# A change to a kernel

A Trainium2 kernel in raw Bass. Each change is traced through the code before it is run; then its result is given, and at the end why.

## The inputs

From the reference program:

~~~python
D_MODEL = 1024
BATCH = 1
SEQ = 512
DEPTH = 1
CHUNK = 64
Q_BLOCK = 128
EPS = 1e-6
H_M = 4
W_M = D_MODEL // 2
DH_M = W_M // H_M
CONV_K = 4
H_F = 8
W_F = D_MODEL // 2
DH_F = W_F // H_F
D_FF = (8 * D_MODEL + 3 * 256 - 1) // (3 * 256) * 256
IN_SIZES = (W_M, W_M, W_M, W_M, H_M, H_M, W_F, W_F, W_F, H_F, D_MODEL, D_MODEL)
N_IN = sum(IN_SIZES)
MF_OFF = 4 * W_M + H_M
FF_OFF = 4 * W_M + 2 * H_M + 3 * W_F
kernel_name = "hybrid_mlstm_fox_block"
_drawn_inputs = setup_inputs
def setup_inputs(seed: int = 0) -> dict:
    key = jax.random.key(seed)
    ks = jax.random.split(key, 16)
    def dense(k, shape, fan_in):
        return jax.random.normal(k, shape, jnp.float32) * fan_in ** -0.5
    def gain(k, shape):
        return 1.0 + 0.02 * jax.random.normal(k, shape, jnp.float32)
    x = jax.random.normal(ks[0], (BATCH, SEQ, D_MODEL), jnp.float32)
    norm1_g = gain(ks[1], (DEPTH, D_MODEL))
    w_in = dense(ks[2], (DEPTH, D_MODEL, N_IN), D_MODEL)
    b_in = 0.02 * jax.random.normal(ks[3], (DEPTH, N_IN), jnp.float32)
    b_in = b_in.at[:, MF_OFF:MF_OFF + H_M].add(jnp.linspace(3.0, 6.0, H_M))
    b_in = b_in.at[:, FF_OFF:FF_OFF + H_F].add(jnp.linspace(2.0, 6.0, H_F))
    conv_w = dense(ks[4], (DEPTH, CONV_K, 2 * W_M), CONV_K)
    conv_b = 0.02 * jax.random.normal(ks[5], (DEPTH, 2 * W_M), jnp.float32)
    mlstm_norm_g = gain(ks[6], (DEPTH, W_M))
    w_br_mlstm = dense(ks[7], (DEPTH, W_M, D_MODEL), W_M)
    w_br_fox = dense(ks[8], (DEPTH, W_F, D_MODEL), W_F)
    w_out = dense(ks[9], (DEPTH, D_MODEL, D_MODEL), D_MODEL)
    norm2_g = gain(ks[10], (DEPTH, D_MODEL))
    w_gate = dense(ks[11], (DEPTH, D_MODEL, D_FF), D_MODEL)
    w_up = dense(ks[12], (DEPTH, D_MODEL, D_FF), D_MODEL)
    w_down = dense(ks[13], (DEPTH, D_FF, D_MODEL), D_FF)
    norm_f_g = gain(ks[14], (D_MODEL,))
    return {"x": x, "norm1_g": norm1_g, "w_in": w_in, "b_in": b_in,
            "conv_w": conv_w, "conv_b": conv_b, "mlstm_norm_g": mlstm_norm_g,
            "w_br_mlstm": w_br_mlstm, "w_br_fox": w_br_fox, "w_out": w_out,
            "norm2_g": norm2_g, "w_gate": w_gate, "w_up": w_up, "w_down": w_down,
            "norm_f_g": norm_f_g}
def setup_inputs(seed=0):
    import zlib
    import numpy as np
    out = dict(_drawn_inputs(seed))
    spreads = {}
    factors = {'norm1_g': 4.34,
     'conv_b': 52.859,
     'mlstm_norm_g': 8.0,
     'norm2_g': 4.102,
     'norm_f_g': 8.235}
    for name, (base, spread) in spreads.items():
        noise = np.random.default_rng([zlib.crc32(name.encode()), seed]).standard_normal(out[name].shape)
        drawn = base * np.exp(spread * noise) if base else spread * noise
        out[name] = jnp.asarray(drawn.astype(out[name].dtype))
    for name, factor in factors.items():
        out[name] = (out[name] * factor).astype(out[name].dtype)
    return out
~~~

## The kernel

This version passes the check below. Parts that the changes do not touch are left out, as marked.

~~~python
import numpy as np
import concourse.bass as bass
from concourse import mybir
from contextlib import ExitStack
F32 = mybir.dt.float32
F32R = mybir.dt.float32r
BF16 = mybir.dt.bfloat16
ACT = mybir.ActivationFunctionType
ALU = mybir.AluOpType
AX = mybir.AxisListType
P = 128
D = 1024
SEQ = 512
ROWS = SEQ // P
KD = D // P
HALF = D // 2
H_M, H_F = 4, 8
W_M = W_F = D // 2
DH_M, DH_F = W_M // H_M, W_F // H_F
KB = W_M // P
# ... lines 21 to 24 left out
LANES = H_M + H_F
# ... lines 26 to 35 left out
V_QK, V_MO, V_FQK, V_GM, V_GF = 0, 8, 12, 20, 28
# ... lines 37 to 41 left out
def block_kernel(nc, x, norm1_g, w_in, b_in, conv_w, conv_b, mlstm_norm_g, w_br_mlstm,
# ... lines 43 to 92 left out
    G_BR = len(granules)
# ... lines 94 to 120 left out
    with ctx:
        base = (nc.sbuf_base + 31) // 32 * 32
        def at(name, shape, dtype, offset):
            return nc.alloc_sbuf_tensor_at(name, shape, dtype, offset=base + offset)
        K = 1024
        A = 0
        x_nat = at("x_nat", [P, ROWS, D], F32, A)
        v_m = at("v_m", [P, ROWS, H_M, DH_M + 1], F32, A)
        v_f = at("v_f", [P, ROWS, W_F], F32, A + 8256)
# ... lines 130 to 142 left out
        W = G + 8 * K
        work = [at(f"work{i}", [P, SEQ], F32, W + 2 * K * i) for i in range(6)]
        square_out = at("square_out", [P, SEQ], F32, W + 8 * K)
        R = W + 12 * K
        q_m = at("q_m", [P, H_M, SEQ], F32, R)
        k_m = at("k_m", [P, H_M, SEQ], F32, R + 8 * K)
        q_f = at("q_f", [P, KB, SEQ], F32, R + 16 * K)
        k_f = at("k_f", [P, KB, SEQ], F32, R + 24 * K)
        o_gate = at("o_gate", [P, KB, SEQ], F32, R + 32 * K)
        ymT_hi = at("ymT_hi", [P, KB, SEQ], F32R, R + 40 * K)
        ymT_lo = at("ymT_lo", [P, KB, SEQ], F32R, R + 48 * K)
        yfT_hi = at("yfT_hi", [P, KB, SEQ], F32R, R + 56 * K)
        yfT_lo = at("yfT_lo", [P, KB, SEQ], F32R, R + 64 * K)
        xn = [at(f"xn{i}", [P, D], F32, R + 56 * K + 4 * K * i) for i in range(2)]
        z_pad = at("z_pad", [P, CONV_K - 1 + SEQ], F32, R + 64 * K)
# ... lines 158 to 164 stand in the diff
        upper = at("upper", [P, P], F32, R + 86 * K)
        ones = at("ones", [P, P], F32, R + 86 * K + 512)
        mixT_hi = at("mixT_hi", [P, KD, SEQ], F32R, R)
        mixT_lo = at("mixT_lo", [P, KD, SEQ], F32R, R + 16 * K)
        mix_sum = [at(f"mix_sum{i}", [P, SEQ], F32, R + 72 * K + 2 * K * i) for i in range(2)]
        xn2 = [at(f"xn2{i}", [P, D], F32, R + 40 * K + 4 * K * i) for i in range(2)]
        aT_hi = at("aT_hi", [P, F_BLOCKS, SEQ], F32R, R)
        aT_lo = at("aT_lo", [P, F_BLOCKS, SEQ], F32R, R + 44 * K)
        S = R + 88 * K
# ... lines 174 to 180 left out
        ident = small("ident", [P, P])
        ident_b = small("ident_b", [P, P], BF16)
        mask_b = small("mask_b", [P, P], BF16)
        mask_T = small("mask_T", [P, P], BF16)
        pick = small("pick", [P, LANES], F32R)
# ... lines 186 to 193 left out
        before = small("before", [P, ROWS, H_M])
# ... lines 195 to 199 left out
        neg_max = small("neg_max", [P, 4])
        row_sum = small("row_sum", [P, 4])
        row_inv = small("row_inv", [P, 4])
# ... lines 203 to 208 left out
        psum = [ctx.enter_context(nc.psum_tensor(f"bank{i}", [P, 512], F32)) for i in range(8)]
        def sem(name):
            return ctx.enter_context(nc.semaphore(name))
        x_in = [sem(f"x_in{r}") for r in range(ROWS)]
        gain1_in, vec_in, gbias_in, vbias_in = (sem(n) for n in ("gain1_in", "vec_in", "gbias_in", "vbias_in"))
        first_in = sem("first_in")
        gained, last_half = sem("gained"), sem("last_half")
        gain2_in, gain3_in, xagain_in = sem("gain2_in"), sem("gain3_in"), sem("xagain_in")
        stage_in = [sem(f"stage_in{i}") for i in range(STAGES)]
        hi_split, lo_split, used = sem("hi_split"), sem("lo_split"), sem("granule_used")
        consts = sem("consts")
        vec_T, vec_ready = sem("vec_T"), sem("vec_ready")
        norm = [{n: sem(f"{n}_{i}") for n in ("squared", "summed", "rstd_ready", "xn_ready", "xn_T",
                                              "hT_hi_ready", "hT_lo_ready")} for i in range(3)]
        z_padded, conv_tap, conv_tanh, qk_ready = (sem(n) for n in ("z_padded", "conv_tap", "conv_tanh", "qk_ready"))
        v_ready, v_ones = sem("v_ready"), sem("v_ones")
        fq_ready, fk_ready, mo_tanh, o_ready = (sem(n) for n in ("fq_ready", "fk_ready", "mo_tanh", "o_ready"))
# ... lines 226 to 232 stand in the diff
        y_mT, y_m32, ymT_hi_ready, ymT_lo_ready = (sem(n) for n in ("y_mT", "y_m32", "ymT_hi_ready", "ymT_lo_ready"))
        logits, fox_max, fox_exp, fox_norm, fox_T, fox_pv = (sem(n) for n in ("logits", "fox_max", "fox_exp", "fox_norm", "fox_T", "fox_pv"))
        fox_PT = [sem("fox_PT_even"), sem("fox_PT_odd")]
        yfT_hi_ready, yfT_lo_ready = sem("yfT_hi_ready"), sem("yfT_lo_ready")
        gate_tanh, mix_step, mix_hi_ready, mix_lo_ready = (sem(n) for n in ("gate_tanh", "mix_step", "mix_hi_ready", "mix_lo_ready"))
        row_out, x1_ready = sem("row_out"), sem("x1_ready")
        ffn_tanh, ffn_step, aT_hi_ready, aT_lo_ready = (sem(n) for n in ("ffn_tanh", "ffn_step", "aT_hi_ready", "aT_lo_ready"))
        row_down, x2_ready, stored = sem("row_down"), sem("x2_ready"), sem("stored")
        block = ctx.enter_context(nc.Block())
        def pair(i, j):
            return i * (i + 1) // 2 + j
# ... lines 244 to 262 left out
        def _(sp):
            def load_slot(s):
                for n, (view, src) in enumerate(slots[s][1]):
                    landed = first_in if s == 0 and n == 0 else stage_in[s % STAGES]
                    sp.dma_start(view(stage[s % STAGES][:, :]), src).then_inc(landed, 16)
            def load_rows(r):
                sp.dma_start(x_nat[:, r, :], x_rows[r]).then_inc(x_in[r], 16)
            load_rows(0)
            load_rows(1)
            sp.dma_start(gain_a[:, :], norm1_g.rearrange("(a n) -> a n", a=1).to_broadcast([P, D])).then_inc(gain1_in, 16)
# ... lines 273 to 279 left out
            for row, src in vec_loads:
                n = src.shape[0] // P
                sp.dma_start(vec_raw[row:row + n, :], src.rearrange("(a n) -> a n", n=P)).then_inc(vec_in, 16)
            sp.dma_start(gate_bias[0:2 * H_M, :], b_in[C_MI:C_MI + 2 * H_M].rearrange("(n a) -> n a", a=1)).then_inc(gbias_in, 16)
            sp.dma_start(gate_bias[2 * H_M:2 * H_M + H_F, :], b_in[C_FF:C_FF + H_F].rearrange("(n a) -> n a", a=1)).then_inc(gbias_in, 16)
            for n, c in enumerate((C_MV, C_FV)):
                sp.dma_start(v_bias[:, n, :], b_in[c:c + W_M].rearrange("(a n) -> a n", a=1).to_broadcast([P, W_M])).then_inc(vbias_in, 16)
            for s in range(STAGES, len(slots)):
                if s == 12:
                    sp.wait_ge(v_ready, 2 * ROWS)
                    sp.dma_start(gain_b[:, :], norm2_g.rearrange("(a n) -> a n", a=1).to_broadcast([P, D])).then_inc(gain2_in, 16)
# ... lines 291 to 297 stand in the diff
                load_slot(s)
            for r in range(ROWS - 1):
                sp.wait_ge(norm[2]["xn_ready"], r + 1)
                sp.dma_start(out_rows[r], x1[:, r, :]).then_inc(stored, 16)
            for n, (ready, count) in enumerate(((norm[2]["xn_ready"], ROWS), (last_half, 1))):
                sp.wait_ge(ready, count)
                cols = slice(n * HALF, (n + 1) * HALF)
                sp.dma_start(out_rows[ROWS - 1][:, cols], x1[:, ROWS - 1, cols]).then_inc(stored, 16)
            sp.wait_ge(stored, 16 * (ROWS + 1))
        @block.gpsimd
        def _(pool):
            steps = [0]
            def const(ins):
                ins.then_inc(consts, 1)
                steps[0] += 1
# ... lines 313 to 322 left out
            pool.wait_ge(consts, steps[0])
            for t in (ident, ident_b):
                const(pool.affine_select(out=t[:, :], in_=t[:, :], compare_op=ALU.not_equal, fill=1.0, base=0,
                                         pattern=[[-1, P]], channel_multiplier=1))
            for at_row in (0, LO):
                const(pool.affine_select(out=pick[:, :], in_=pick[:, :].bitcast(F32), compare_op=ALU.not_equal,
                                         fill=1.0, base=-at_row, pattern=[[-1, LANES]], channel_multiplier=1))
                pool.wait_ge(consts, steps[0])
            const(pool.affine_select(out=mask_b[:, :], in_=mask_b[:, :], compare_op=ALU.is_ge, fill=NEG,
                                     base=0, pattern=[[-1, P]], channel_multiplier=1))
            const(pool.affine_select(out=mask_T[:, :], in_=mask_T[:, :], compare_op=ALU.is_ge, fill=-NEG,
# ... lines 334 to 339 stand in the diff
                    if i == 0 and r == 2:
                        pool.wait_ge(hi_split, 1)
                        pool.tensor_tensor(ring(w_lo, 0), staged(0), ring(w_hi, 0).bitcast(F32),
                                           ALU.subtract).then_inc(lo_split, 1)
                    pool.wait_ge(norm[i]["summed"], 2 * (r + 1))
# ... lines 345 to 349 left out
            for i in range(H_M + 1):
                if i >= 1:
                    h = i - 1
                    pool.wait_ge(h_mean, 2 * h + 2)
                    if h >= 1:
                        pool.wait_ge(y_m, h)
                    pool.tensor_tensor(head_rs[:, :], head_ms[:, :], minus_half[:, :],
                                       ALU.pow).then_inc(h_rstd, 1)
                if i < H_M:
# ... lines 359 to 362 left out
                    pool.tensor_tensor(work[2][:, :], work[h % 2][:, :], work[h % 2][:, :],
                                       ALU.mult).then_inc(h_squared, 1)
# ... lines 365 to 367 left out
        def _(act):
            def square(i, src, r, halves):
                for half in halves:
# ... lines 371 to 373 left out
                    act.activation(square_out[:, :], src[:, r, half * HALF:(half + 1) * HALF], ACT.Square,
                                   accum_out=square_sum[:, r, half:half + 1]).then_inc(norm[i]["squared"], 1)
                    count_squares[i] += 1
            count_squares = [0, 0, 0]
            def take_hT_hi(i, r):
                for half in range(2):
                    act.wait_ge(norm[i]["xn_T"], 2 * r + half + 1)
                    bank = norm_bank(i, r, half)
# ... lines 382 to 384 left out
            def split_hi(g):
                if g >= N_GRAN:
                    return
                wait_stage(act, g)
                if g >= RING:
                    act.wait_ge(used, g - RING + 1)
                act.activation(ring(w_hi, g), staged(g), ACT.Copy).then_inc(hi_split, 1)
# ... lines 392 to 409 left out
            for g in range(G_MO):
                if g + AHEAD > N_FIRST:
                    split_hi(g + AHEAD)
                if g in qk_block:
# ... lines 414 to 423 left out
                    act.activation(z_pad[:, CONV_K - 1:], psum[qk_bank(b)][:, :], ACT.Identity,
                                   bias=vec[:, V_QK + b:V_QK + b + 1]).then_inc(z_padded, 1)
                if g == G_MV:
                    conv_tanh_of(7)
                if g == G_GATE + 2:
# ... lines 429 to 431 left out
                    act.activation(softp, softp, ACT.Ln, bias=1.0).then_inc(gate_ln, 1)
                if g == G_MV + 2:
                    act.wait_ge(consts, N_CONSTS)
                    for n, (a, b) in enumerate(ROW_CHUNKS):
                        act.wait_ge(frame_T, n + 1)
                        act.activation(rows_both[0:LANES, a * P:b * P], psum[5 + n][0:LANES, 0:(b - a) * P],
                                       ACT.Copy).then_inc(rows_hi_ready, 1)
                if G_FQK + KB <= g < G_MO:
                    b = g - G_FQK - KB
                    act.wait_ge(used, g + 1)
                    act.activation(k_f[:, b, :], psum[fqk_bank(KB + b)][:, :], ACT.Identity,
                                   bias=vec[:, V_FQK + KB + b:V_FQK + KB + b + 1]).then_inc(fk_ready, 1)
            act.wait_ge(m_step, 2)
            act.activation(m_floor[:, :, :], m_floor[:, :, :], ACT.Exp, scale=-1.0).then_inc(floor_ready, 1)
            def take_ymT_hi(h):
                act.wait_ge(y_m32, h + 1)
                act.activation(ymT_hi[:, h, :], work[4 + h % 2][:, :], ACT.Copy).then_inc(ymT_hi_ready, 1)
            def mo_tanh_of(h):
                act.wait_ge(used, G_MO + h + 1)
                if h >= 1:
                    act.wait_ge(o_ready, h)
                act.activation(mo_half_tanh[:, :], psum[3][:, :], ACT.Tanh, scale=0.5,
                               bias=vec_half[:, V_MO + h:V_MO + h + 1]).then_inc(mo_tanh, 1)
            for h in range(H_M):
# ... lines 456 to 459 left out
                for j in range(ROWS):
                    for q in range(j, ROWS):
                        o = decay_at(j) + (q - j) * P
                        m = stab_masked[h % 2] if q == j else psum[2]
                        act.activation(decay[h % 2][:, o:o + P], m[:, q * P:(q + 1) * P],
                                       ACT.Exp, scale=-1.0,
                                       bias=frame[:, ROWS * q + j, h:h + 1]).then_inc(decay_exp, 1)
                if h >= 2:
                    take_ymT_hi(h - 2)
                split_hi(G_MO + h + AHEAD)
# ... lines 470 to 492 stand in the diff
                act.activation(work[2 + n][:, :], psum[bank][:, :], ACT.Tanh, scale=0.5,
                               bias=vec_half[:, col:col + 1]).then_inc(gate_tanh, 1)
            def first_gate_tanh(n):
                act.wait_ge(used, G_BR + n + 1)
                if n == 0:
# ... lines 498 to 524 stand in the diff
                for n in range(6):
                    if c == 0 and n < 4:
                        continue
                    g = G_BR + 6 * c + n
                    split_hi(g + AHEAD)
                    act.wait_ge(used, g + 1)
# ... lines 531 to 533 left out
                    else:
                        b = 2 * c + n - 4
                        act.wait_ge(mix_step, 3 * b + 3)
                        act.activation(mixT_hi[:, b, :], mix_sum[b % 2][:, :], ACT.Copy, scale=0.5).then_inc(mix_hi_ready, 1)
# ... lines 538 to 585 left out
        def _(dve):
# ... lines 587 to 597 left out
            def take_hT_lo(i, r):
                for half in range(2):
                    dve.wait_ge(norm[i]["hT_hi_ready"], 2 * r + half + 1)
                    bank = norm_bank(i, r, half)
# ... lines 602 to 604 left out
            def split_lo(g):
                if g >= N_GRAN:
                    return
                dve.wait_ge(hi_split, g + 1)
                if g == 1:
                    dve.wait_ge(lo_split, 1)
                if g == G_GATE:
                    n = LANES + H_M
                    dve.tensor_tensor(ring(w_hi, g)[:, :, LO:LO + n], staged(g)[:, :, 0:n],
                                      ring(w_hi, g)[:, :, 0:n].bitcast(F32), ALU.subtract).then_inc(lo_split, 1)
                    return
                dve.tensor_tensor(ring(w_lo, g), staged(g), ring(w_hi, g).bitcast(F32),
                                  ALU.subtract).then_inc(lo_split, 1)
# ... lines 618 to 645 left out
            for g in range(G_MO):
# ... lines 647 to 656 left out
                if g in qk_block:
# ... lines 658 to 666 left out
                    for j in range(1, CONV_K):
                        dve.wait_ge(conv_tap, CONV_K * b + j)
                        c = V_CONVW + 8 * j + b
                        dve.scalar_tensor_tensor(out=u[:, :], in0=z_pad[:, j:j + SEQ], scalar=vec[:, c:c + 1],
                                                 in1=u[:, :], op0=ALU.mult, op1=ALU.add).then_inc(conv_tap, 1)
                if g == G_MV:
                    qk_of(7)
                if g == G_GATE + 2:
# ... lines 675 to 678 left out
                    dve.tensor_scalar(abs_neg, lanes, -1.0, None, ALU.mult).then_inc(gates_ready, 1)
# ... lines 680 to 685 left out
                if g == G_MV:
# ... lines 687 to 700 left out
                    for q in range(1, ROWS):
                        tot = tots[:, q - 1, :]
                        step(dve.tensor_tensor(frame[:, ROWS * q:ROWS * q + q, :],
                                               frame[:, ROWS * (q - 1):ROWS * (q - 1) + q, :],
                                               tots[:, q - 1:q, :].to_broadcast([P, q, LANES]), ALU.add))
                        step(dve.tensor_tensor(before[:, q, :], before[:, q - 1, :], tot[:, 0:H_M], ALU.add))
                    assert n == FRAME_STEPS
                if g == G_MV + 2:
                    for n, (a, b) in enumerate(ROW_CHUNKS):
# ... lines 710 to 715 stand in the diff
                    dve.wait_ge(vbias_in, 32)
                    dve.wait_ge(norm[0]["xn_ready"], ROWS)
                    for r in range(ROWS):
                        if n == 0:
                            dve.tensor_tensor(v_m[:, r, :, 0:DH_M], psum[V_BANKS[0][r]][:, :].rearrange("p (h d) -> p h d", h=H_M),
                                              v_bias[:, 0, :].rearrange("p (h d) -> p h d", h=H_M), ALU.add).then_inc(v_ready, 1)
                        else:
                            dve.tensor_tensor(v_f[:, r, :], psum[V_BANKS[1][r]][:, :], v_bias[:, 1, :], ALU.add).then_inc(v_ready, 1)
                if G_FQK <= g < G_FQK + KB:
                    b = g - G_FQK
                    dve.wait_ge(used, g + 1)
                    dve.tensor_scalar(q_f[:, b, :], psum[fqk_bank(b)][:, :], vec[:, V_FQK + b:V_FQK + b + 1],
                                      DH_F ** -0.5, ALU.add, ALU.mult).then_inc(fq_ready, 1)
                if G_FQK <= g < G_MO:
                    for u in spread_units(g - G_FQK):
                        q, h = u // H_M, u % H_M
                        dve.wait_ge(g_spread, u + 1)
                        dve.reduce_max(m_stab[:, q, h:h + 1], psum[spread_bank(u)][:, 0:(q + 1) * P], AX.X).then_inc(g_max, 1)
# ... lines 734 to 737 left out
            def take_ymT(h):
                dve.wait_ge(y_mT, h + 1)
                dve.wait_ge(o_ready, h + 1)
                if h >= 2:
                    dve.wait_ge(ymT_lo_ready, h - 1)
                dve.tensor_tensor(work[4 + h % 2][:, :], psum[head_T_bank(h)][:, :], o_gate[:, h, :], ALU.mult).then_inc(y_m32, 1)
                dve.wait_ge(ymT_hi_ready, h + 1)
                dve.tensor_tensor(ymT_lo[:, h, :], work[4 + h % 2][:, :], ymT_hi[:, h, :].bitcast(F32),
                                  ALU.subtract).then_inc(ymT_lo_ready, 1)
# ... lines 747 to 755 left out
            def head_mean_square(h):
                dve.wait_ge(h_squared, h + 1)
                if h >= 1:
                    dve.wait_ge(h_rstd, h)
                dve.reduce_sum(head_ms[:, :], work[2][:, :].rearrange("p (q d) -> p q d", q=ROWS), AX.X).then_inc(h_mean, 1)
                dve.wait_ge(h_mean, 2 * h + 1)
                dve.tensor_scalar(head_ms[:, :], head_ms[:, :], 1.0 / DH_M, EPS, ALU.mult, ALU.add).then_inc(h_mean, 1)
# ... lines 763 to 773 left out
            def head_output(h):
# ... lines 775 to 788 left out
                dve.reciprocal(den[:, :], den[:, :]).then_inc(den_step, 1)
                dve.wait_ge(den_step, 5 * h + 5)
                if h >= 2:
                    dve.wait_ge(y_m, h - 1)
                for n in range(2):
                    dve.tensor_tensor(work[h % 2][:, 256 * n:256 * n + 256].rearrange("p (q d) -> p q d", q=2),
                                      pair_tile(n)[:, :, 0:DH_M],
                                      den[:, 2 * n:2 * n + 2].rearrange("p (q a) -> p q a", a=1).to_broadcast([P, 2, DH_M]),
                                      ALU.mult).then_inc(h_m, 1)
            def head_normalise(h):
                dve.wait_ge(h_rstd, h + 1)
                if h >= 1:
                    dve.wait_ge(y_mT, h)
                dve.tensor_tensor(work[3][:, :].rearrange("p (q d) -> p q d", q=ROWS),
                                  work[h % 2][:, :].rearrange("p (q d) -> p q d", q=ROWS),
                                  head_rs[:, :].rearrange("p (q a) -> p q a", a=1).to_broadcast([P, ROWS, DH_M]),
                                  ALU.mult).then_inc(y_m, 1)
            def open_gate(h):
                dve.wait_ge(mo_tanh, h + 1)
                dve.tensor_scalar(o_gate[:, h, :], mo_half_tanh[:, :], 1.0,
                                  vec_half[:, V_NORM + h:V_NORM + h + 1], ALU.add, ALU.mult).then_inc(o_ready, 1)
            for h in range(H_M):
# ... lines 811 to 814 left out
                if h >= 2:
                    take_ymT(h - 2)
                if h >= 1:
                    head_mean_square(h - 1)
                split_lo(G_MO + h + AHEAD)
                if h >= 1:
                    head_normalise(h - 1)
                if h < H_M - 1:
                    open_gate(h)
# ... lines 824 to 878 stand in the diff
                    if c or n >= 4:
                        split_lo(G_BR + 6 * c + n + AHEAD)
                    if n >= 4:
                        j, b = n - 4, 2 * c + n - 4
                        dve.wait_ge(used, G_BR + 6 * c + n + 1)
                        dve.wait_ge(gate_tanh, 4 * c + 4)
                        if b >= 2:
                            dve.wait_ge(mix_lo_ready, b - 1)
# ... lines 887 to 893 stand in the diff
                        dve.scalar_tensor_tensor(out=work[0][:, :], in0=work[4 + j][:, :], scalar=1.0, in1=psum[2 * j + 1][:, :],
                                                 op0=ALU.add, op1=ALU.mult).then_inc(mix_step, 1)
                        dve.wait_ge(mix_step, 3 * b + 2)
                        dve.tensor_tensor(s[:, :], s[:, :], work[0][:, :], ALU.add).then_inc(mix_step, 1)
                        dve.wait_ge(mix_hi_ready, b + 1)
                        dve.scalar_tensor_tensor(out=mixT_lo[:, b, :], in0=s[:, :], scalar=0.5,
                                                 in1=mixT_hi[:, b, :].bitcast(F32), op0=ALU.mult,
# ... lines 901 to 975 left out
        def _(pe):
            freed = {}
            def take(bank, by):
                if bank in freed:
                    pe.wait_ge(*freed[bank])
                freed[bank] = by
# ... lines 982 to 985 left out
            def transpose_rows(i, tiles):
                def one(r):
                    pe.wait_ge(norm[i]["xn_ready"], r + 1)
                    for half in range(2):
                        bank = norm_bank(i, r, half)
# ... lines 991 to 1082 left out
            def spread_row(bank, lane, q, first, last):
                n = (q + 1) * P
                cols = slice(pair(q, 0) * P, pair(q, 0) * P + n)
                both = pick[:, lane:lane + 1].to_broadcast([P, P])
                pe.matmul(psum[bank][:, 0:n], both, rows_both[:, cols], start=first, stop=False)
                return pe.matmul(psum[bank][:, q * P:n], ident_b[:, :], mask_b[:, :], start=False, stop=last)
            for b in range(8):
                z_columns(G_FQK + b, fqk_bank(b), (fq_ready, b + 1) if b < KB else (fk_ready, b - KB + 1))
                if b == 0:
                    pe.wait_ge(rows_lo_ready, 3)
                for u in spread_units(b):
                    q, h = u // H_M, u % H_M
                    take(spread_bank(u), (g_max, u + 1))
                    spread_row(spread_bank(u), h, q, True, True).then_inc(g_spread, 1)
            def mlstm_scores(h):
# ... lines 1098 to 1105 left out
                for j in range(ROWS):
# ... lines 1107 to 1109 left out
                    pe.matmul(psum[4 + min(j, 2)][:, o:o + SEQ - j * P], k_m[:, h, j * P:(j + 1) * P],
                              q_m[:, h, j * P:SEQ], start=True, stop=True).then_inc(s_m, 1)
            def mlstm_values(h):
                if h == 0:
                    pe.wait_ge(v_ready, ROWS)
                    pe.wait_ge(v_ones, 1)
                for q in range(ROWS):
                    if q % 2 == 0:
                        take(q // 2, (h_m, 2 * h + q // 2 + 1))
# ... lines 1119 to 1122 left out
                                         decay[h % 2][:, o:o + P], v_m[:, j, h, :], start=(j == 0), stop=(j == q))
                    if q % 2:
                        last.then_inc(num_m, 1)
            def mlstm_transpose(h):
                pe.wait_ge(y_m, h + 1)
                take(head_T_bank(h), (y_m32, h + 1))
# ... lines 1129 to 1163 stand in the diff
                if k0 == 0:
                    pe.wait_ge(lo_split, g + 1)
                    take(3, (mo_tanh, b + 1))
                for k in range(k0, k1):
                    last = three(psum[3][:, :], ring(w_hi, g)[:, k, :], ring(w_lo, g)[:, k, :], hT_hi[:, k, :],
                                 hT_lo[:, k, :], k == 0, k == KD - 1)
                if k1 == KD:
# ... lines 1171 to 1181 left out
            fox_logits(1)
            mo_columns(3, 6, KD)
            mlstm_transpose(2)
            def gate_piece(i):
                n, k = i // KD, i % KD
                g = G_BR + n
                if k == 0:
                    pe.wait_ge(lo_split, g + 1)
                    take(7, (gate_tanh, n + 1))
                last = three(psum[7][:, :], ring(w_hi, g)[:, k, :], ring(w_lo, g)[:, k, :], hT_hi[:, k, :], hT_lo[:, k, :],
# ... lines 1192 to 1212 stand in the diff
                    if c:
                        z_columns(G_BR + 6 * c + n, GATE_BANKS[n], (gate_tanh, 4 * c + n + 1))
                if c == 0:
                    pe.wait_ge(ymT_lo_ready, H_M)
                for j in range(2):
                    g, b = G_BR + 6 * c + 4 + j, 2 * c + j
                    pe.wait_ge(lo_split, g + 1)
                    columns(g, 2 * j, (mix_step, 3 * b + 1), ymT_hi, ymT_lo, 0, KB, False)
                    if b == 0:
                        pe.wait_ge(yfT_lo_ready, KB)
                    columns(g, 2 * j + 1, (mix_step, 3 * b + 2), yfT_hi, yfT_lo, KB, KB)
# ... lines 1224 to 1267 left out
            for r in range(ROWS):
                for d in range(D_GRAN - RING, D_GRAN):
                    g = G_DOWN + D_GRAN + d
                    if r == 0:
                        pe.wait_ge(lo_split, g + 1)
                    last = row_product(g, r, r, aT_hi, aT_lo, 2 * d, False, d == D_GRAN - 1)
                    if r == ROWS - 1:
                        last.then_inc(used, 1)
# ... lines 1276 to 1287 stand in the diff
    return 2 * r + half if i == 0 else 4 + (2 * r + half) % 4
def qk_bank(b):
    return (2, 3, 0, 4)[b % 4]
def fqk_bank(b):
    return b % 4
# ... lines 1293 to 1304 stand in the diff
    import concourse.bacc as bacc
    from concourse.bass_utils import run_bass_kernel_spmd
    nc = bacc.Bacc("TRN2", target_bir_lowering=False, num_devices=1)
    arrays, args = {}, []
    for name in _INS:
# ... lines 1310 to 1312 left out
    out = nc.dram_tensor("out_block", (1, SEQ, D), F32, kind="ExternalOutput").ap()
# ... lines 1314 to 1316 left out
~~~

## The check

Each version is built for the chip and then run in the instruction-level simulator with its race detector on. The run must end, and the outputs must be finite and agree with the reference within bounds. A version can fail by a data race, a semaphore race, a deadlock, NaN or inf, wrong values, a read of memory that it has not written, or a refusal by the build. The simulator fills memory that was never written with NaN and refuses most reads of bytes that still belong to an earlier tile. The race detector takes semaphore waits and drains, with what follows from them, as order. Queue order serves between TensorE's matmuls and transposes, except in the row-tile case below; on another engine it does not order a compute instruction's write after an earlier compute instruction's read, whatever the distance. It also counts as data races, when nothing orders them, two engines on one PSUM bank and 32-partition quadrant, reads included; two matmuls from different row tiles of one tiling mode into one bank and quadrant; and two Pool instructions in which different Q7 cores both read or both write the same 16 partitions, the cores being counted from each operand's start partition. A wait on an engine's compute instruction covers its earlier compute instructions. Most reads of SBUF or PSUM bytes last written under another tensor's name are refused, padding included.

## Change 1, to the kernel above

~~~diff
--- before.py
+++ after.py
@@ -158,7 +158,7 @@
         N_E = sum(SEQ - P * j for j in range(ROWS))
         decay = [at(f"decay{i}", [P, N_E], F32, R + 56 * K + 5 * K * i) for i in range(2)]
         rows_both = at("rows_both", [P, 10 * P], F32R, R + 72 * K)
-        probs = [at(f"probs{i}", [P, SEQ], F32, R + 82 * K + 2 * K * i) for i in range(3)]
+        probs = [at(f"probs{i}", [P, SEQ], F32, R + 80 * K + 2 * K * i) for i in range(4)]
         mo_half_tanh = at("mo_half_tanh", [P, SEQ], F32, R + 70 * K)
         stab_masked = [at(f"stab_masked{i}", [P, SEQ], F32, R + 82 * K + 2 * K * i) for i in range(2)]
         vec_raw = at("vec_raw", [N_VEC, P], F32, R + 82 * K)
@@ -226,7 +226,7 @@
         gate_rows_ready, gates_T, gates_ready = sem("gate_rows_ready"), sem("gates_T"), sem("gates_ready")
         gate_abs, gate_exp, gate_ln, log_f_ready = (sem(n) for n in ("gate_abs", "gate_exp", "gate_ln", "log_f_ready"))
         cum_done, frame_step, frame_T = sem("cum_done"), sem("frame_step"), sem("frame_T")
-        rows_hi_ready, rows_lo_ready = sem("rows_hi_ready"), sem("rows_lo_ready")
+        rows_hi_ready, rows_lo_ready, rows_low_half = sem("rows_hi_ready"), sem("rows_lo_ready"), sem("rows_low_half")
         g_spread, g_max, m_step, floor_ready = (sem(n) for n in ("g_spread", "g_max", "m_step", "floor_ready"))
         m_spread, s_m, decay_exp, m_masked, weighted = (sem(n) for n in ("m_spread", "s_m", "decay_exp", "m_masked", "weighted"))
         num_m, den_step, h_m, h_squared, h_mean, h_rstd, y_m = (sem(n) for n in ("num_m", "den_step", "h_m", "h_squared", "h_mean", "h_rstd", "y_m"))
@@ -291,7 +291,7 @@
                     sp.wait_ge(norm[0]["xn_ready"], ROWS)
                     sp.dma_start(gain_a[:, :], norm_f_g.rearrange("(a n) -> a n", a=1).to_broadcast([P, D])).then_inc(gain3_in, 16)
                 if s == S_OUT - 4:
-                    sp.wait_ge(fox_pv, 32)
+                    sp.wait_ge(fox_pv, FOX_PAIRS)
                     sp.wait_ge(num_m, 2 * H_M)
                     sp.dma_start(x1[:, :, :], x[0].rearrange("(r p) d -> p r d", p=P)).then_inc(xagain_in, 16)
                 sp.wait_ge(lo_split, slots[s - STAGES][0])
@@ -334,6 +334,11 @@
                                      base=0, pattern=[[1, P]], channel_multiplier=-1))
             const(pool.affine_select(out=upper[:, :], in_=upper[:, :], compare_op=ALU.is_ge, fill=0.0,
                                      base=0, pattern=[[1, P]], channel_multiplier=-1))
+            for at_row in (HALF_ARRAY, HALF_ARRAY + LO):
+                const(pool.affine_select(out=pick[:, H_M:LANES], in_=pick[:, H_M:LANES].bitcast(F32),
+                                         compare_op=ALU.not_equal, fill=1.0, base=-at_row - H_M,
+                                         pattern=[[-1, H_F]], channel_multiplier=1))
+                pool.wait_ge(consts, steps[0])
             assert steps[0] == N_CONSTS
             def rows_rstd(i):
                 for r in range(ROWS):
@@ -470,23 +475,25 @@
                 if h < H_M - 1:
                     mo_tanh_of(h)
             def take_yfT_hi(hp):
-                act.wait_ge(fox_pv, 8 * (hp + 1))
-                act.activation(yfT_hi[:, hp, :], psum[hp % 2][:, :], ACT.Copy).then_inc(yfT_hi_ready, 1)
-            def fox_softmax(u):
-                _, q, _ = fox_unit(u)
+                act.wait_ge(fox_pv, ROWS * (hp + 1))
+                act.activation(yfT_hi[:, hp, :], psum[0][:, :], ACT.Copy).then_inc(yfT_hi_ready, 1)
+            def fox_softmax(v):
+                _, q = fox_pair(v)
                 n = (q + 1) * P
-                act.wait_ge(fox_max, u + 1)
-                if u >= 3:
-                    act.wait_ge(fox_T, u - 2)
-                act.activation(probs[u % 3][:, 0:n], psum[4 + u % 3][:, 0:n], ACT.Exp,
-                               bias=neg_max[:, u % 4:u % 4 + 1],
-                               accum_out=row_sum[:, u % 4:u % 4 + 1]).then_inc(fox_exp, 1)
-            def fox_take_odd(u):
-                _, q, _ = fox_unit(u)
+                for h2 in range(2):
+                    u = 2 * v + h2
+                    act.wait_ge(fox_max, u + 1)
+                    if v >= 2:
+                        act.wait_ge(fox_T, u - 3)
+                    act.activation(probs[u % 4][:, 0:n], psum[logit_bank(u)][:, 0:n], ACT.Exp,
+                                   bias=neg_max[:, u % 4:u % 4 + 1],
+                                   accum_out=row_sum[:, u % 4:u % 4 + 1]).then_inc(fox_exp, 1)
+            def fox_take_odd(v):
+                _, q = fox_pair(v)
                 n = (q + 1) * P
-                act.wait_ge(fox_T, u + 1)
-                if u >= 2:
-                    act.wait_ge(fox_pv, u - 1)
+                act.wait_ge(fox_T, 2 * v + 2)
+                if v >= 1:
+                    act.wait_ge(fox_pv, v)
                 act.activation(work[1][:, 0:n], psum[3][:, 0:n], ACT.Copy).then_inc(fox_PT[1], 1)
             def gate_tanh_of(c, n, bank):
                 col = (V_GM, V_GF)[n // 2] + 2 * c + n % 2
@@ -498,27 +505,25 @@
                     act.wait_ge(ymT_lo_ready, H_M)
                 gate_tanh_of(0, n, 7)
             act.wait_ge(decay_exp, 10 * H_M)
-            for u in range(32 + 2):
-                n = (u - FILL_FROM) // KD - 1
-                gate_done = u > FILL_FROM and (u - FILL_FROM) % KD == 0
-                if gate_done:
-                    first_gate_tanh(n)
-                if u < 32:
-                    fox_softmax(u)
-                if u == 1:
-                    mo_tanh_of(3)
-                if u == 3:
-                    act.wait_ge(y_m, H_M)
-                if u >= 2 and u % 2:
-                    fox_take_odd(u - 2)
-                if u in (3, 5):
-                    take_ymT_hi(u // 2 + 1)
-                if n in (0, 1) and (u - FILL_FROM) % KD == 2:
-                    split_hi(G_BR + 4 + n)
-                if u in (6, 8):
-                    split_hi(G_BR + 2 + (u - 6) // 2)
-                if u >= 8 and u % 8 == 4:
-                    take_yfT_hi(u // 8 - 1)
+            fox_softmax(0)
+            fox_softmax(1)
+            mo_tanh_of(3)
+            take_ymT_hi(2)
+            act.wait_ge(y_m, H_M)
+            for v in range(FOX_PAIRS):
+                if v >= ROWS and v % ROWS == 0:
+                    take_yfT_hi(v // ROWS - 1)
+                if v > FILL_FROM and v % 4 == FILL_FROM:
+                    first_gate_tanh(v // 4 - 1)
+                fox_take_odd(v)
+                if v in (2, 3):
+                    split_hi(G_BR + v)
+                if v + 2 < FOX_PAIRS:
+                    fox_softmax(v + 2)
+                if v == 1:
+                    take_ymT_hi(3)
+                if v in (6, 10):
+                    split_hi(G_BR + 4 + (v - 6) // 4)
             take_yfT_hi(KB - 1)
             first_gate_tanh(3)
             for c in range(4):
@@ -710,6 +715,10 @@
                         dve.wait_ge(rows_hi_ready, n + 1)
                         dve.tensor_tensor(rows_both[LO:LO + LANES, a * P:b * P], psum[5 + n][0:LANES, 0:(b - a) * P],
                                           rows_both[0:LANES, a * P:b * P].bitcast(F32), ALU.subtract).then_inc(rows_lo_ready, 1)
+                    for n, (a, b) in enumerate(ROW_CHUNKS):
+                        dve.wait_ge(rows_lo_ready, n + 1)
+                        dve.tensor_copy(rows_both[HALF_ARRAY:HALF_ARRAY + LO + LANES, a * P:b * P],
+                                        rows_both[0:LO + LANES, a * P:b * P].bitcast(F32)).then_inc(rows_low_half, 1)
                 if g in (G_FV - 1, G_FQK - 1):
                     n = (G_FV - 1, G_FQK - 1).index(g)
                     dve.wait_ge(used, g + 1)
@@ -824,55 +833,58 @@
             head_output(3)
             def take_yfT_lo(hp):
                 dve.wait_ge(yfT_hi_ready, hp + 1)
-                dve.tensor_tensor(yfT_lo[:, hp, :], psum[hp % 2][:, :], yfT_hi[:, hp, :].bitcast(F32),
+                dve.tensor_tensor(yfT_lo[:, hp, :], psum[0][:, :], yfT_hi[:, hp, :].bitcast(F32),
                                   ALU.subtract).then_inc(yfT_lo_ready, 1)
-            def fox_row_max(u):
-                _, q, _ = fox_unit(u)
-                dve.wait_ge(logits, u + 1)
-                if u >= 4:
-                    dve.wait_ge(fox_exp, u - 3)
-                dve.tensor_reduce(neg_max[:, u % 4:u % 4 + 1], psum[4 + u % 3][:, 0:(q + 1) * P], AX.X, ALU.max,
-                                  negate=True).then_inc(fox_max, 1)
-            def fox_divide(u):
-                _, q, _ = fox_unit(u)
+            def fox_row_max(v):
+                _, q = fox_pair(v)
+                for h2 in range(2):
+                    u = 2 * v + h2
+                    dve.wait_ge(logits, u + 1)
+                    if v >= 2:
+                        dve.wait_ge(fox_exp, u - 3)
+                    dve.tensor_reduce(neg_max[:, u % 4:u % 4 + 1], psum[logit_bank(u)][:, 0:(q + 1) * P], AX.X, ALU.max,
+                                      negate=True).then_inc(fox_max, 1)
+            def fox_divide(v):
+                _, q = fox_pair(v)
                 n = (q + 1) * P
-                dve.wait_ge(fox_exp, u + 1)
-                if u >= 1:
-                    dve.wait_ge(fox_norm, 2 * u)
-                dve.reciprocal(row_inv[:, 0:1], row_sum[:, u % 4:u % 4 + 1]).then_inc(fox_norm, 1)
-                dve.wait_ge(fox_norm, 2 * u + 1)
-                dve.tensor_scalar(probs[u % 3][:, 0:n], probs[u % 3][:, 0:n], row_inv[:, 0:1], None,
-                                  ALU.mult).then_inc(fox_norm, 1)
-            def fox_take_even(u):
-                _, q, _ = fox_unit(u)
+                for h2 in range(2):
+                    u = 2 * v + h2
+                    dve.wait_ge(fox_exp, u + 1)
+                    if u >= 1:
+                        dve.wait_ge(fox_norm, 2 * u)
+                    dve.reciprocal(row_inv[:, 0:1], row_sum[:, u % 4:u % 4 + 1]).then_inc(fox_norm, 1)
+                    dve.wait_ge(fox_norm, 2 * u + 1)
+                    dve.tensor_scalar(probs[u % 4][:, 0:n], probs[u % 4][:, 0:n], row_inv[:, 0:1], None,
+                                      ALU.mult).then_inc(fox_norm, 1)
+            def fox_take_even(v):
+                _, q = fox_pair(v)
                 n = (q + 1) * P
-                dve.wait_ge(fox_T, u + 1)
-                if u >= 2:
-                    dve.wait_ge(fox_pv, u - 1)
+                dve.wait_ge(fox_T, 2 * v + 1)
+                if v >= 1:
+                    dve.wait_ge(fox_pv, v)
                 dve.tensor_copy(work[0][:, 0:n], psum[2][:, 0:n]).then_inc(fox_PT[0], 1)
-            for u in range(32 + 2):
-                if u < 32:
-                    fox_row_max(u)
-                if 1 <= u < 33:
-                    fox_divide(u - 1)
-                if u == 1:
-                    head_mean_square(3)
-                if u >= 2 and u % 2 == 0:
-                    fox_take_even(u - 2)
-                if u == 2:
-                    head_normalise(3)
-                if u == 3:
-                    take_ymT(2)
-                if u == 4:
+            fox_row_max(0)
+            head_mean_square(3)
+            fox_divide(0)
+            fox_row_max(1)
+            head_normalise(3)
+            take_ymT(2)
+            for v in range(FOX_PAIRS):
+                fox_take_even(v)
+                if v >= ROWS and v % ROWS == 0:
+                    take_yfT_lo(v // ROWS - 1)
+                if v + 1 < FOX_PAIRS:
+                    fox_divide(v + 1)
+                if v + 2 < FOX_PAIRS:
+                    fox_row_max(v + 2)
+                if v == 0:
                     open_gate(3)
-                if u == 5:
+                if v == 1:
                     take_ymT(3)
-                if u in (7, 9):
-                    split_lo(G_BR + 2 + (u - 7) // 2)
-                if u > FILL_FROM + KD and (u - FILL_FROM) % KD == 3 and u < FILL_FROM + 3 * KD:
-                    split_lo(G_BR + 4 + (u - FILL_FROM) // KD - 1)
-                if u >= 8 and u % 8 == 4:
-                    take_yfT_lo(u // 8 - 1)
+                if v in (2, 3):
+                    split_lo(G_BR + v)
+                if v in (6, 10):
+                    split_lo(G_BR + 4 + (v - 6) // 4)
             take_yfT_lo(KB - 1)
             for c in range(4):
                 for n in range(6):
@@ -887,7 +899,7 @@
                         if b >= 1:
                             dve.wait_ge(mix_step, 3 * b)
                         if b == 0:
-                            dve.wait_ge(fox_pv, 32)
+                            dve.wait_ge(fox_pv, FOX_PAIRS)
                         s = mix_sum[b % 2]
                         dve.scalar_tensor_tensor(out=s[:, :], in0=work[2 + j][:, :], scalar=1.0, in1=psum[2 * j][:, :],
                                                  op0=ALU.add, op1=ALU.mult).then_inc(mix_step, 1)
@@ -1129,35 +1141,51 @@
                 for q in range(ROWS):
                     last = pe.transpose(psum[head_T_bank(h)][:, q * P:(q + 1) * P], work[3][:, q * P:(q + 1) * P], ident[:, :])
                 last.then_inc(y_mT, 1)
-            def fox_logits(u):
-                hp, q, h2 = fox_unit(u)
-                if u == 0:
+            def fox_logits(v):
+                hp, q = fox_pair(v)
+                if v == 0:
                     pe.wait_ge(fq_ready, KB)
                     pe.wait_ge(fk_ready, KB)
-                bank, n = 4 + u % 3, (q + 1) * P
-                head = slice(h2 * DH_F, (h2 + 1) * DH_F)
-                take(bank, (fox_exp, u + 1))
-                pe.matmul(psum[bank][:, 0:n], q_f[head, hp, q * P:(q + 1) * P], k_f[head, hp, 0:n], start=True, stop=False)
-                spread_row(bank, H_M + 2 * hp + h2, q, False, True).then_inc(logits, 1)
-            def fox_transpose(u):
-                _, q, _ = fox_unit(u)
-                pe.wait_ge(fox_norm, 2 * u + 2)
-                take(2 + u % 2, (fox_PT[u % 2], u // 2 + 1))
+                    pe.wait_ge(rows_low_half, 3)
+                n = (q + 1) * P
+                cols = slice(pair(q, 0) * P, pair(q, 0) * P + n)
+                banks = [psum[logit_bank(2 * v + h2)] for h2 in range(2)]
+                heads = [slice(h2 * DH_F, (h2 + 1) * DH_F) for h2 in range(2)]
+                for h2 in range(2):
+                    take(logit_bank(2 * v + h2), (fox_exp, 2 * v + h2 + 1))
+                for h2, head in enumerate(heads):
+                    pe.matmul(banks[h2][:, 0:n], q_f[head, hp, q * P:(q + 1) * P], k_f[head, hp, 0:n],
+                              start=True, stop=False)
+                for h2, head in enumerate(heads):
+                    lane = H_M + 2 * hp + h2
+                    pe.matmul(banks[h2][:, 0:n], pick[head, lane:lane + 1].to_broadcast([DH_F, P]), rows_both[head, cols],
+                              start=False, stop=False)
+                for h2 in range(2):
+                    pe.matmul(banks[h2][:, q * P:n], ident_b[:, :], mask_b[:, :], start=False,
+                              stop=True).then_inc(logits, 1)
+            def fox_transpose(v):
+                _, q = fox_pair(v)
+                for h2 in range(2):
+                    u = 2 * v + h2
+                    pe.wait_ge(fox_norm, 2 * u + 2)
+                    take(2 + h2, (fox_PT[h2], v + 1))
+                    for j in range(q + 1):
+                        last = pe.transpose(psum[2 + h2][:, j * P:(j + 1) * P], probs[u % 4][:, j * P:(j + 1) * P], ident[:, :])
+                    last.then_inc(fox_T, 1)
+            def fox_values(v):
+                hp, q = fox_pair(v)
+                if v == 0:
+                    pe.wait_ge(v_ready, 2 * ROWS)
+                for h2 in range(2):
+                    pe.wait_ge(fox_PT[h2], v + 1)
+                if v % ROWS == 0:
+                    take(0, (yfT_lo_ready, hp + 1))
                 for j in range(q + 1):
-                    last = pe.transpose(psum[2 + u % 2][:, j * P:(j + 1) * P], probs[u % 3][:, j * P:(j + 1) * P], ident[:, :])
-                last.then_inc(fox_T, 1)
-            def fox_values(u):
-                hp, q, h2 = fox_unit(u)
-                if u == 0:
-                    pe.wait_ge(v_ready, 2 * ROWS)
-                pe.wait_ge(fox_PT[u % 2], u // 2 + 1)
-                if u % 8 == 0:
-                    take(hp % 2, (yfT_lo_ready, hp + 1))
-                c = (2 * hp + h2) * DH_F
-                for j in range(q + 1):
-                    last = pe.matmul(psum[hp % 2][h2 * DH_F:(h2 + 1) * DH_F, q * P:(q + 1) * P],
-                                     v_f[:, j, c:c + DH_F], work[u % 2][:, j * P:(j + 1) * P],
-                                     start=(j == 0), stop=(j == q))
+                    for h2 in range(2):
+                        c = (2 * hp + h2) * DH_F
+                        last = pe.matmul(psum[0][h2 * DH_F:(h2 + 1) * DH_F, q * P:(q + 1) * P],
+                                         v_f[:, j, c:c + DH_F], work[h2][:, j * P:(j + 1) * P],
+                                         start=(j == 0), stop=(j == q))
                 last.then_inc(fox_pv, 1)
             def mo_columns(b, k0, k1):
                 g = G_MO + b
@@ -1192,21 +1220,18 @@
                              k == 0, k == KD - 1)
                 if k == KD - 1:
                     last.then_inc(used, 1)
-            for u in range(2, 35):
-                if u < 32:
-                    fox_logits(u)
-                if u == 4:
+            for v in range(FOX_PAIRS):
+                fox_transpose(v)
+                if v + 2 < FOX_PAIRS:
+                    fox_logits(v + 2)
+                if v == 0:
                     mlstm_transpose(3)
-                if u < 34:
-                    fox_transpose(u - 2)
-                first_piece = (u - FILL_FROM) % KD == 0
-                if u >= FILL_FROM and not first_piece:
-                    gate_piece(u - FILL_FROM)
-                if u >= 3:
-                    fox_values(u - 3)
-                if u >= FILL_FROM and first_piece:
-                    gate_piece(u - FILL_FROM)
-            for i in range(35 - FILL_FROM, 4 * KD):
+                if v >= FILL_FROM:
+                    gate_piece(2 * (v - FILL_FROM))
+                fox_values(v)
+                if v >= FILL_FROM:
+                    gate_piece(2 * (v - FILL_FROM) + 1)
+            for i in range(2 * (FOX_PAIRS - FILL_FROM), 4 * KD):
                 gate_piece(i)
             for c in range(4):
                 for n in range(4):
@@ -1276,12 +1301,14 @@
                 if r < ROWS - 1:
                     last.then_inc(row_down, 1)
 LO = 32
-N_CONSTS = 17
+HALF_ARRAY = 64
+FOX_PAIRS = ROWS * H_F // 2
+N_CONSTS = 19
 FRAME_STEPS = 10
 WARM_UP = 16
 ROW_CHUNKS = ((0, 4), (4, 8), (8, 10))
 N_FIRST = 3
-FILL_FROM = 4
+FILL_FROM = 2
 GATE_BANKS = (6, 4, 5, 7)
 V_BANKS = ((2, 3, 0, 4), (5, 6, 7, 1))
 def norm_bank(i, r, half):
@@ -1293,12 +1320,14 @@
 def spread_bank(u):
     return 4 + u % 4
 def head_T_bank(h):
-    return 7 if h < 3 else 1
+    return 7
+def logit_bank(u):
+    return (4, 5, 6, 1)[u % 4]
 def spread_units(b):
     return range(3 * b, min(3 * b + 3, ROWS * H_M))
-def fox_unit(u):
-    q, head = ((0, 0), (1, 0), (2, 0), (3, 0), (3, 1), (2, 1), (1, 1), (0, 1))[u % 8]
-    return u // 8, q, head
+def fox_pair(v):
+    q = (0, 1, 2, 3, 3, 2, 1, 0)[v % 8]
+    return v // 4, q
 _INS = ["x", "norm1_g", "w_in", "b_in", "conv_w", "conv_b", "mlstm_norm_g", "w_br_mlstm", "w_br_fox",
         "w_out", "norm2_g", "w_gate", "w_up", "w_down", "norm_f_g"]
 def kernel(**inputs):
~~~

### Trace

1. Hunks in order.
- `probs` goes from 3 tiles at R+82K to 4 at R+80K.
- New semaphore `rows_low_half`.
- SP waits `fox_pv` for FOX_PAIRS.
- Pool adds two `affine_select` on `pick[:, H_M:LANES]`.
- ACT, DVE and PE fox loops go from 32 units to 16 pairs.
- DVE copies `rows_both[0:44]` to partitions 64..107.
- Logit banks become (4,5,6,1), value bank is 0, head_T bank is 7.
- N_CONSTS 19, FILL_FROM 2, `fox_pair` replaces `fox_unit`.

2. `pick`. The kept condition is channel - at_row - 4 - idx != 0, and lane = 4+idx, so the ones land at channel at_row+lane: 64+lane and 96+lane. The copy puts hi rows at 64+lane and lo rows (32+lane) at 96+lane. A 64-row product over `head` h2=0 takes rows lane and 32+lane; h2=1 takes 64+lane and 96+lane. Each gives hi+lo once. Lanes 0..3 are untouched, so the 128-row `spread_row` for the mLSTM lanes still counts each value once. Each select is followed by `pool.wait_ge(consts, steps[0])`. 17+2 = 19 meets the assert.

3. Is the copy legal and fed? It spans 44 partitions from 64, with source start 0, one SBUF input and F32 bits into F32R. Rows 12..31 must be initialised; that line is left out, but `spread_row` already reads all 128 rows of `rows_both`. `dve.wait_ge(rows_lo_ready, n + 1)` orders the subtract before the copy, and that subtract waited on ACT's hi rows, issued after ACT's `N_CONSTS` wait.

4. Does `spread_row` race with the copy? It reads partitions 64..107 and PE waits only `rows_lo_ready` 3, which the last subtract posts before the copies. The other waits decide. Before the first spread, `z_columns(G_FQK, 0, ...)` takes bank 0, last used by `V_BANKS[0][2]` and drained by DVE's `v_ready` add at g = G_FV-1. With MV's 512 columns in four granules, that trip is G_MV+3, after the copies at G_MV+2. The wait on a later DVE instruction covers them. The granule sizes are left out, but bank 5, used by unit 1, is drained later still. The order holds on what is printed. Fox products have `rows_low_half` 3 as well.

5. Row tiles. For v=0, h2=0 uses rows 0..63 into bank 4 and h2=1 rows 64..127 into bank 5. For v=1 the banks are 6 and 1. Even u always has banks 4 or 6, odd u 5 or 1, so the two row tiles never share a bank. The following `ident_b` matmul uses the whole array, a different mode. `start=True` stands only on the q·k product of each bank, so the later two accumulate onto it, as the Trainium skill's PSUM page describes.

6. Bank 1 at `fox_logits(1)`. Its previous user is `mlstm_values(3)`, freed at `h_m` 8 by `head_output(3)`. No values call is printed after `fox_logits(1)`, so it lies earlier. Can DVE reach `head_output(3)`? Its loop wants `split_lo(G_MO+3+AHEAD)`. Branch splitting resumes at G_BR+4+AHEAD after G_BR+5, so AHEAD is 2 and that granule is G_BR+1. RING must be at least 4, since the old ACT split G_BR+4 at u=14, before granule 1 was used. G_BR+1 then needs at most the MO+1 granule used. No cycle.

7. Prologue. ACT: softmax 0 and 1, `mo_tanh_of(3)`, `take_ymT_hi(2)`, y_m 4. DVE: row_max 0, mean square, divide 0, row_max 1, normalise 3, `take_ymT(2)`. PE: logits 0 and 1, mo_columns 3, transpose 2, then the loop. `take_ymT(2)` waits `ymT_hi_ready` 3, which ACT posts after `y_m32` 3; the y_m wait is behind that and `head_normalise(3)` came before. PE's transpose(3) takes bank 7 on `y_m32` 3, already coming. `open_gate(3)` at v=0 has `mo_tanh` 4, and `take_ymT(3)` at v=1 has PE's v=0 transpose.

8. Middle trip v=6. PE transpose(6) needs `fox_norm` 26 then 28, done in DVE v=5. `fox_logits(8)` takes banks on `fox_exp` 13 and 14, from ACT v=4. `gate_piece(8)` takes bank 7 on `gate_tanh` 1: ACT posts it at the start of v=6 after `used` G_BR+1, incremented by piece 7 at PE v=5. `split_hi(G_BR+4)` with RING 4 needs that same count. At v=10 G_BR+5 needs granule 1, finished by piece 15 at v=9.
Trip v=4: values(4) wants `yfT_lo_ready` 1. ACT's `take_yfT_hi(0)` needs `fox_pv` 4, DVE follows with lo after `fox_take_even(4)`, and PE has issued transpose(4) before values(4).
Last: v=15 leaves pieces 28..31; piece 24 at v=14 gets `gate_tanh` 3. Softmax and logits stop at pair 15.

9. Reuse of small tiles. `probs[u % 4]` and `row_sum` are rewritten after `fox_T` u-3, which is the transpose of u-4, itself behind that unit's divide. `neg_max` waits `fox_exp` u-3. `row_inv` waits `fox_norm` 2u. `work[0]` and `work[1]` wait `fox_pv` v; the first ACT write of `work[1]` is behind y_m 4. For the first DVE write of `work[0]`, `head_normalise(3)` waited y_mT 3, itself behind y_m 3.

10. Bytes. `probs[0]` covers 80K..82K; `rows_both` ends at 77K, and the complete printed list has no other live tile there. `probs[1]` and `probs[2]` lie on `stab_masked`, whose ACT reads are closed by `decay_exp` 40. `probs[3]` lies on `upper` and `ones`; their PE reads precede `logits`, which reaches ACT through `fox_max`. Transposes read only the 0:n columns that Exp wrote.

11. Values. The two heads write bank 0 at partitions 0..63 and 64..127, so each `start` clears its own quadrants. `fox_pair` gives every hp the q set {0,1,2,3}. `work[h2]` matches head h2, and `fox_pv` sits on the last h2=1 matmul. Afterwards bank 1 is freed at `fox_exp` 32 (u=31) and bank 0 at `yfT_lo_ready` 4. The `mix_sum` overwrite of `rows_both` waits `fox_pv` 16.

12. Weighing: no fault survives. The riskiest access is DVE's write to `rows_both[64:108]` beside the full-height `spread_row` reads, closed by the bank take on `v_ready` before the first spread. Residual doubt sits in left-out granule constants and in the PE lines before `fox_logits(1)`. The forecast is a pass.

Verdict before the run: it passes the check (chance of passing: 84 in 100).

### Result

The version passed the check. It also gave the right result on a Trainium2 chip.

## Why change 1 passed

A near version deadlocked:

~~~text
DeadlockException: Deadlock detected!
simulate(): machine quiescent with 19 timeline(s) still parked — deadlock:
  core 0 I-1894: parked on SemWait { wait: SyncWait { sync_type: semaphore, id: 190, ant_name: Some("fox_T"), wait_mode: sem_ge_imm, wait_value: Some(5), wait_reg: None }, receive_overhead_ns: 11 }
  core 0 I-191: parked on SemWait { wait: SyncWait { sync_type: semaphore, id: 117, ant_name: Some("lo_split"), wait_mode: sem_ge_imm, wait_value: Some(33), wait_reg: None }, receive_overhead_ns: 0 }
[cut]
~~~

From that version to this one:

~~~diff
--- before.py
+++ after.py
@@ -521,8 +521,8 @@
                 if v + 2 < FOX_PAIRS:
                     fox_softmax(v + 2)
-                if v == 2:
+                if v == 1:
                     take_ymT_hi(3)
-                if v in (5, 9):
-                    split_hi(G_BR + 4 + (v - 5) // 4)
+                if v in (6, 10):
+                    split_hi(G_BR + 4 + (v - 6) // 4)
             take_yfT_hi(KB - 1)
             first_gate_tanh(3)
@@ -878,12 +878,12 @@
                 if v + 2 < FOX_PAIRS:
                     fox_row_max(v + 2)
+                if v == 0:
+                    open_gate(3)
                 if v == 1:
-                    open_gate(3)
-                if v == 2:
                     take_ymT(3)
                 if v in (2, 3):
                     split_lo(G_BR + v)
-                if v in (5, 9):
-                    split_lo(G_BR + 4 + (v - 5) // 4)
+                if v in (6, 10):
+                    split_lo(G_BR + 4 + (v - 6) // 4)
             take_yfT_lo(KB - 1)
             for c in range(4):
@@ -1309,5 +1309,5 @@
 ROW_CHUNKS = ((0, 4), (4, 8), (8, 10))
 N_FIRST = 3
-FILL_FROM = 1
+FILL_FROM = 2
 GATE_BANKS = (6, 4, 5, 7)
 V_BANKS = ((2, 3, 0, 4), (5, 6, 7, 1))
~~~

The easiest place to break was bank 7, shared by `mlstm_transpose(3)` and the first gate piece. The transpose runs in PE trip 0 and registers `(y_m32, h + 1)`, so `gate_piece(0)` waits for `y_m32` 4. Only DVE's `take_ymT(3)` posts that.

In the near version `FILL_FROM = 1` puts `gate_piece(0)` in PE trip 1, while `take_ymT(3)` stands in DVE trip 2, behind `fox_take_even(2)`. That call waits `fox_T` 2 * 2 + 1 = 5, which PE posts in `fox_transpose(2)`, after the gate piece. PE waits for DVE and DVE for PE. The message shows `fox_T` 5. It does not name the engine, but ACT would stop first at `fox_T` 6 in `fox_take_odd(2)`, so DVE is the likely one. The wait on `lo_split` 33 is likely downstream.

Here `if v == 1: take_ymT(3)` follows `fox_take_even(1)`, which needs only `fox_T` 3, and `FILL_FROM = 2` moves the gate piece behind `fox_transpose(2)`. `open_gate(3)` at v == 0 supplies `o_ready` 4. Either move alone seems to break the cycle (not run). The rule comes from the code: each engine issues in order, so a wait may not sit ahead of the instruction that leads to its own increment.

The trace in hindsight. Step 7 came closest to the deciding place: it placed `open_gate(3)` at v=0 and `take_ymT(3)` at v=1 after PE's transpose. It did not follow bank 7 to `gate_piece(0)`, whose wait on `y_m32` 4 is the one that the near version deadlocks on; step 8 began with piece 8. Steps 5 and 8 to 11 recount correctly. Step 4 rested on left-out granule constants and on the unseen body of `z_columns`, and step 6 on left-out PE lines. The pass settles in the simulator that the copy into partitions 64 to 107 does not race with `spread_row` and that `fox_logits(1)` gets bank 1. The right result on the chip is reported separately.

To carry over. When fill work on a shared PSUM bank is moved to an earlier trip of one engine's loop, find the bank's previous user and the trip in which the other engine frees it, and check that no wait ahead of that freeing instruction needs something the first engine issues after its own wait.
